# A fourth seven-product quad at the head of the first down trip of every chunk, with its weight forms prepared in the last up trip

A Trainium2 kernel in raw Bass, reviewed for correctness before it was run.

## The reference

~~~python
import jax, jax.numpy as jnp
from jax import lax
import numpy as np
D_MODEL = 2048
BATCH = 1
SEQ = 256
DEPTH = 1
CONF_WIDTH = D_MODEL // 2
CONF_KERNEL = 31
SCONV_WIDTH = D_MODEL // 2
SCONV_KERNEL = 3
HEAD_DIM = 64
N_Q_HEADS = (D_MODEL // 2) // HEAD_DIM
N_KV_HEADS = 4
Q_WIDTH = N_Q_HEADS * HEAD_DIM
KV_WIDTH = N_KV_HEADS * HEAD_DIM
WINDOW = 128
BLOCK = 128
N_BRANCH = 3
D_FF = 4 * D_MODEL
RMS_EPS = 1e-6
LN_EPS = 1e-5
IN_SPLITS = (CONF_WIDTH, CONF_WIDTH,
             SCONV_WIDTH, SCONV_WIDTH, SCONV_WIDTH,
             Q_WIDTH, KV_WIDTH, KV_WIDTH,
             N_BRANCH * D_MODEL)
IN_WIDTH = sum(IN_SPLITS)
kernel_name = "hybrid_conformer_shortconv_swa_sink_block"
def rmsnorm(x, g):
    xf = x.astype(jnp.float32)
    y = xf * lax.rsqrt(jnp.mean(xf * xf, axis=-1, keepdims=True) + RMS_EPS)
    return y.astype(x.dtype) * g
def layernorm(x, g, b):
    xf = x.astype(jnp.float32)
    mu = jnp.mean(xf, axis=-1, keepdims=True)
    var = jnp.mean(jnp.square(xf - mu), axis=-1, keepdims=True)
    y = (xf - mu) * lax.rsqrt(var + LN_EPS)
    return y.astype(x.dtype) * g + b
def causal_depthwise_conv(x, w):
    k, c = w.shape
    return lax.conv_general_dilated(
        x, w[:, None, :].astype(x.dtype), window_strides=(1,),
        padding=((k - 1, 0),), dimension_numbers=("NWC", "WIO", "NWC"),
        feature_group_count=c)
def split_columns(u):
    outs, start = [], 0
    for width in IN_SPLITS:
        outs.append(u[..., start:start + width])
        start += width
    return outs
def sliding_window_sink_attention(q, k, v, sinks):
    b, s, _ = q.shape
    nb = s // BLOCK
    grp = N_Q_HEADS // N_KV_HEADS
    qb = q.reshape(b, nb, BLOCK, N_KV_HEADS, grp, HEAD_DIM)
    def band(t):
        t = t.reshape(b, s, N_KV_HEADS, HEAD_DIM)
        prev = jnp.pad(t, ((0, 0), (BLOCK, 0), (0, 0), (0, 0)))[:, :s]
        prev = prev.reshape(b, nb, BLOCK, N_KV_HEADS, HEAD_DIM)
        cur = t.reshape(b, nb, BLOCK, N_KV_HEADS, HEAD_DIM)
        return jnp.concatenate([prev, cur], axis=2)
    kb, vb = band(k), band(v)
    scores = jnp.einsum("bnqhgd,bnkhd->bnhgqk", qb, kb,
                        preferred_element_type=jnp.float32) * (HEAD_DIM ** -0.5)
    blk = jnp.arange(nb)
    qpos = blk[:, None, None] * BLOCK + jnp.arange(BLOCK)[None, :, None]
    kpos = (blk[:, None, None] - 1) * BLOCK + jnp.arange(2 * BLOCK)[None, None, :]
    diff = qpos - kpos
    valid = (diff >= 0) & (diff < WINDOW) & (kpos >= 0)
    scores = jnp.where(valid[None, :, None, None], scores, -jnp.inf)
    sink = sinks.astype(jnp.float32).reshape(1, 1, N_KV_HEADS, grp, 1, 1)
    m = jnp.maximum(jnp.max(scores, axis=-1, keepdims=True), sink)
    p = jnp.exp(scores - m)
    denom = jnp.sum(p, axis=-1, keepdims=True) + jnp.exp(sink - m)
    probs = (p / denom).astype(v.dtype)
    out = jnp.einsum("bnhgqk,bnkhd->bnqhgd", probs, vb)
    return out.reshape(b, s, Q_WIDTH)
def setup_inputs(seed: int = 0) -> dict:
    key = jax.random.key(seed)
    ks = jax.random.split(key, 20)
    f32 = jnp.float32
    def nrm(k, shape, scale):
        return jax.random.normal(k, shape, f32) * scale
    return {
        "x": nrm(ks[0], (BATCH, SEQ, D_MODEL), 1.0),
        "norm_mix_g": 1.0 + nrm(ks[1], (DEPTH, D_MODEL), 0.02),
        "w_in": nrm(ks[2], (DEPTH, D_MODEL, IN_WIDTH), D_MODEL ** -0.5),
        "gate_b": nrm(ks[3], (DEPTH, N_BRANCH, D_MODEL), 0.02),
        "conf_dw": nrm(ks[4], (DEPTH, CONF_KERNEL, CONF_WIDTH), CONF_KERNEL ** -0.5),
        "conf_ln_g": 1.0 + nrm(ks[5], (DEPTH, CONF_WIDTH), 0.02),
        "conf_ln_b": nrm(ks[6], (DEPTH, CONF_WIDTH), 0.02),
        "w_conf_out": nrm(ks[7], (DEPTH, CONF_WIDTH, D_MODEL), CONF_WIDTH ** -0.5),
        "sconv_w": nrm(ks[8], (DEPTH, SCONV_KERNEL, SCONV_WIDTH), SCONV_KERNEL ** -0.5),
        "w_sconv_out": nrm(ks[9], (DEPTH, SCONV_WIDTH, D_MODEL), SCONV_WIDTH ** -0.5),
        "sinks": nrm(ks[10], (DEPTH, N_Q_HEADS), 0.5),
        "w_attn_out": nrm(ks[11], (DEPTH, Q_WIDTH, D_MODEL), Q_WIDTH ** -0.5),
        "w_mix_out": nrm(ks[12], (DEPTH, D_MODEL, D_MODEL), D_MODEL ** -0.5),
        "norm_ffn_g": 1.0 + nrm(ks[13], (DEPTH, D_MODEL), 0.02),
        "w_up": nrm(ks[14], (DEPTH, D_MODEL, D_FF), D_MODEL ** -0.5),
        "w_down": nrm(ks[15], (DEPTH, D_FF, D_MODEL), D_FF ** -0.5),
        "final_g": 1.0 + nrm(ks[16], (D_MODEL,), 0.02),
    }
def reference(x, norm_mix_g, w_in, gate_b, conf_dw, conf_ln_g, conf_ln_b, w_conf_out,
              sconv_w, w_sconv_out, sinks, w_attn_out, w_mix_out, norm_ffn_g,
              w_up, w_down, final_g):
    b, s, d = x.shape
    for l in range(DEPTH):
        h = rmsnorm(x, norm_mix_g[l])
        u = h @ w_in[l]
        a_val, a_gate, b_gate, c_gate, b_h, q, k, v, g = split_columns(u)
        a = a_val * jax.nn.sigmoid(a_gate)
        a = causal_depthwise_conv(a, conf_dw[l])
        a = jax.nn.silu(layernorm(a, conf_ln_g[l], conf_ln_b[l]))
        y_a = a @ w_conf_out[l]
        sc = causal_depthwise_conv(c_gate * b_h, sconv_w[l])
        y_b = (b_gate * sc) @ w_sconv_out[l]
        y_c = sliding_window_sink_attention(q, k, v, sinks[l]) @ w_attn_out[l]
        gates = jax.nn.sigmoid(g.reshape(b, s, N_BRANCH, d) + gate_b[l])
        merged = gates[:, :, 0] * y_a + gates[:, :, 1] * y_b + gates[:, :, 2] * y_c
        x = x + merged @ w_mix_out[l]
        h = rmsnorm(x, norm_ffn_g[l])
        x = x + jnp.square(jax.nn.relu(h @ w_up[l])) @ w_down[l]
    return rmsnorm(x, final_g)
_drawn_inputs = setup_inputs
def setup_inputs(seed=0):
    import zlib
    import numpy as np
    out = dict(_drawn_inputs(seed))
    spreads = {}
    factors = {'norm_mix_g': 2.852,
     'gate_b': 8.0,
     'conf_ln_g': 60.392,
     'conf_ln_b': 64.0,
     'sinks': 64.0,
     'norm_ffn_g': 11.644,
     'final_g': 8.469}
    for name, (base, spread) in spreads.items():
        noise = np.random.default_rng([zlib.crc32(name.encode()), seed]).standard_normal(out[name].shape)
        drawn = base * np.exp(spread * noise) if base else spread * noise
        out[name] = __import__('jax').numpy.asarray(drawn.astype(out[name].dtype))
    for name, factor in factors.items():
        out[name] = (out[name] * factor).astype(out[name].dtype)
    return out
~~~

## The kernel before

This version passed the check below.

Parts that the change does not touch are left out, as marked.

~~~python
import concourse.bass as bass
from concourse import mybir
from contextlib import ExitStack
F32 = mybir.dt.float32
F32R = mybir.dt.float32r
ACT = mybir.ActivationFunctionType
ALU = mybir.AluOpType
AX = mybir.AxisListType
P = 128
D = 2048
SEQ = 256
FF = 4 * D
NT = D // P
W2 = D // 2
HT = W2 // P
TAPS = 31
TAPS3 = 3
HD = 64
HEADS = W2 // HD
KVH = 4
KVW = KVH * HD
BLK = 128
SC = 3 * BLK
MASKED = -3.0e38
RMS_EPS = 1e-6
LN_EPS = 1e-5
COLS = 256
KT = 4
ROWS = KT * P
RING = 4
RAW = 8
LOOKAHEAD = 3
KFULL = D // ROWS
DCOLS = 512
DKT = KT * COLS // DCOLS
DROWS = DKT * P
KDOWN = D // DROWS
NBLK = D // DCOLS
C_AVAL, C_AGATE = 0, W2
C_B, C_C, C_BH = 2 * W2, 3 * W2, 4 * W2
C_Q, C_K, C_V = 5 * W2, 6 * W2, 6 * W2 + KVW
C_G = 6 * W2 + 2 * KVW
PR_G2, PR_G1 = 0, 80
PR_LNG, PR_LNB, PR_W3, PR_DW = 128, 136, 144, 256
PR_A, PR_B = 16, 40
class Phase:
    def __init__(self, name, trips, groups, slab0, group0):
        self.name, self.trips, self.slab0, self.group0 = name, trips, slab0, group0
        self.slabs = []
# ... lines 50 to 61 left out
        ph = phases[name] = Phase(name, trips, groups, s, g)
        s, g = s + trips * ph.nslabs, g + trips * ph.ngroups
    for name, trips, groups in (("up", 4, [KFULL] * 2), ("down", NBLK // 2, [KDOWN] * 2)):
        ph = phases[name] = Phase(name, trips, groups, s, g)
        s, g = s + trips * ph.nslabs, g + trips * ph.ngroups
    return phases
PH = plan()
TOKEN_ROWS = ("B", "C", "A", "mix", "down")
BRANCH = {"A": 0, "B": 1, "C": 2}
ORDER = {"B": 0, "C": 1, "A": 2}
CHUNKS = FF // D
CHUNK_SLABS = sum(PH[name].trips * PH[name].nslabs for name in ("up", "down"))
CHUNK_GROUPS = sum(PH[name].trips * PH[name].ngroups for name in ("up", "down"))
TOTAL = PH["up"].slab0 + CHUNKS * CHUNK_SLABS
PAIR = [(0, 0), (0, 1), (1, 0), (1, 1), (0, 2), (1, 2), (0, 3), (1, 3), (0, 4), (1, 4), (0, 5), (1, 5)]
PAIR_ENDS = {False: [(0, 6), (1, 6), (0, 7), (1, 7)], True: [(0, 6), (0, 7), (1, 6), (1, 7)]}
P_BANK = {"P1": 0, "P6": 1, "P7": 2, "P5": 3}
T1, T3, T2, T4 = range(4)
S1, S2, S3, S4 = range(4)
P_SUMS = 5
MIX_QUADS, GATE_QUADS = 3, 6
H_FORMS, AHEAD_FORMS = 3, 6
def last_trip(ph, c, t):
    return ph.name == "down" and isinstance(c, int) and c == CHUNKS - 1 and isinstance(t, int) and t == ph.trips - 1
def order_of(ph, c, t):
    if ph.name == "A":
        return [(n, i, KDOWN) for n, i in PAIR + PAIR_ENDS[False]] + ph.slabs[16:]
    if not (ph.name == "down" or ph.name == "mix" and t == 0):
        return ph.slabs
    return [(n, i, KDOWN) for n, i in PAIR + PAIR_ENDS[last_trip(ph, c, t)]]
def quads(ph, c, t):
    if ph.name == "A" or ph.name == "mix" and t == 0:
        return (6, 10, 14)
    if ph.name != "down":
        return ()
    return (6,) if last_trip(ph, c, t) else (6, 10, 14)
def quad_of(ph, c, t, k):
    at = quads(ph, c, t).index(k)
    if ph.name == "A":
        return t * 3 + at
    return GATE_QUADS + at if ph.name == "mix" else c * (3 * PH["down"].trips) + t * 3 + (at + GATE_QUADS + MIX_QUADS)
def pair_of(ph, c, t):
    if ph.name == "A":
        return t
    return 2 if ph.name == "mix" else c * PH["down"].trips + (t + 3)
def paired(ph, c, t):
    return bool(quads(ph, c, t)) and not last_trip(ph, c, t)
def trip_behind(ph, c, t):
    if ph.name in ("mix", "down") and t:
        return ph, c, t - 1
    if ph.name == "up" and isinstance(t, int) and not (isinstance(c, int) and c == 0):
        return PH["down"], c - 1, PH["down"].trips - 1
    return None
CONV_SHORT = dict(enumerate([2, 2, 2, 1, 2, 2, 2, 0, 1, 1, 1, 0]))
CONV_B = dict(enumerate([1, 1, 2, 1, 0, 2, 2, 1, 1, 1, 2, 1]))
AT = {"scores": 2, "top": (2, 3), "exp": (3, 4), "norm": (4, 5), "transpose": 7, "copy": 7, "values": 9,
      "out": (10, 11)}
TAPS_SHORT, TAPS_B = sum(CONV_SHORT.values()), sum(CONV_B.values())
assert TAPS_SHORT + TAPS_B == TAPS
MERGED_AT = {("A", 1, 2): 0, ("A", 1, 4): 1, ("A", 1, 22): 2, ("mix", 0, 2): 3}
FORMS_HI = {("C", 3, 10): 0, ("A", 0, 1): 1, ("A", 0, 8): 2, ("A", 1, 18): 3, ("mix", 0, 0): 4, ("mix", 0, 3): 5}
FORMS_LO = {("C", 3, 11): 0, ("A", 0, 2): 1, ("A", 0, 9): 2, ("A", 1, 19): 3, ("mix", 0, 1): 4, ("mix", 0, 4): 5}
H_SUMS = {("C", 3, 9): 0, ("A", 0, 0): 1, ("A", 0, 7): 2}
MIX_AT = (4, 6, 10)
MIX_SQ = (5, 6, 7, 15)
def step_of(table, ph, t, k):
    return table.get((ph.name, t, k)) if isinstance(t, int) else None
X_PARTS = ((0, 256), (256, 512), (512, 1024), (1024, 1536), (1536, 2048))
WARM = 6
WARM_GAP = 6
def walk(eng, body):
    def loop(name, c=0, first=0):
        with eng.Fori(first, PH[name].trips) as t:
            body(PH[name], c, t)
    body(PH["glu"], 0, 0)
    loop("glu", first=1)
    for t in range(PH["short"].trips):
        body(PH["short"], 0, t)
    body(PH["kv"], 0, 0)
    for t in range(PH["q"].trips):
        body(PH["q"], 0, t)
    body("v tokens", 0, 0)
    for t in range(PH["B"].trips):
        body(PH["B"], 0, t)
    for t in range(PH["C"].trips):
        body(PH["C"], 0, t)
    for t in range(PH["A"].trips):
        body(PH["A"], 0, t)
    for t in range(PH["mix"].trips):
        body(PH["mix"], 0, t)
    def chunk(c):
        body(PH["up"], c, 0)
        loop("up", c, first=1)
        for t in range(PH["down"].trips):
            body(PH["down"], c, t)
    chunk(0)
    with eng.Fori(1, CHUNKS - 1) as c:
        chunk(c)
    chunk(CHUNKS - 1)
def slab_of(ph, c, t, k):
    return ph.slab0 + k + t * ph.nslabs + c * CHUNK_SLABS
def raw_slot(ph, t, k):
    return (k + (t * ph.nslabs if ph.nslabs % RAW else 0)) % RAW
def group_of(ph, c, t, n):
    return ph.group0 + n + t * ph.ngroups + c * CHUNK_GROUPS
def copies(ph, c, t, n):
    return group_of(ph, 0, t, n) + 1 if ph.name != "up" else PH["B"].group0 + n + (t + c * ph.trips) * ph.ngroups + 1
def build(nc, x, norm_mix_g, w_in, gate_b, conf_dw, conf_ln_g, conf_ln_b, w_conf_out, sconv_w,
# ... lines 170 to 173 left out
    with ctx:
        def sb(name, shape, dt=F32):
            return ctx.enter_context(nc.sbuf_tensor(name, shape, dt))
        def sem(name):
            return ctx.enter_context(nc.semaphore(name))
# ... lines 179 to 185 left out
        PADL = TAPS - 1
        GLU_AT = HT * 2 * SEQ
        CONV_AT = GLU_AT + HT * (PADL + SEQ)
        REGION = CONV_AT + HT * SEQ
        region = sb("region", [P, REGION])
        def view(name, whole, offset, shape, dt=F32):
            return nc.alloc_sbuf_tensor_at(name, shape, dt, offset=nc.lookup_mloc(whole).addr + 4 * offset)
        z_c = view("z_c", region, 0, [P, HT, 2, SEQ], F32R)
# ... lines 194 to 251 left out
        acc = ctx.enter_context(nc.psum_tensor("acc", [P, 8, 512], F32))
# ... lines 253 to 312 left out
        def _(sp):
# ... lines 314 to 316 left out
            def load_slab(ph, c, t, k):
# ... lines 318 to 340 left out
                if not (isinstance(s, int) and s < RAW):
                    sp.wait_ge(lo_done, s - (RAW - 1))
                if ph.name in TOKEN_ROWS:
                    sp.dma_start(wide_rows(w_raw[:, slot]), w[bass.ds(row, DROWS), bass.ds(col, DCOLS)]
# ... lines 345 to 348 left out
            def trip(ph, c, t):
                if ph == "v tokens":
                    return
                for k in range(ph.nslabs):
# ... lines 353 to 357 left out
                    if ph.name == "q" and k == 5 and t == 0:
                        sp.wait_ge(evac_done, PH["kv"].group0 + 1)
                        for half in range(2):
                            for odd in range(2):
# ... lines 362 to 364 left out
                    if ph.name in ("B", "C") and k == 8:
                        if ph.name == "B" and t == 0:
                            sp.wait_ge(evac_done, PH["kv"].group0)
                        else:
                            sp.wait_ge(evac_done, group_of(ph, c, t, 0) - 1)
                        load_bias(ph, t, bias_row)
                    if ph.name == "A" and k == 8:
                        if t == 0:
                            sp.wait_ge(evac_done, ph.group0 - 1)
                        else:
                            sp.wait_ge(g_bias, 4 * t)
                        load_bias(ph, 2 * t, bias_row)
                        load_bias(ph, 2 * t + 1, bias_y)
                    if ph.name == "down" and isinstance(c, int) and c == CHUNKS - 1 and t == 0 and k == 10:
                        sp.wait_ge(slab_used, slab_of(ph, c, 0, 0))
                        rows(gf_row[:, :], final_g[None, :].to_broadcast((P, D)), gf_in)
            def load_bias(ph, t, row):
# ... lines 382 to 397 left out
            for i in range(4):
                b, cols = i // 2, slice((i % 2) * W2, (i % 2 + 1) * W2)
                sp.wait_ge(scaled[i], 1)
                sp.dma_start(out[0][b * P:(b + 1) * P, cols], yg_tok[:, b, cols]).then_inc(stored, 16)
            sp.wait_ge(stored, 64)
        @block.gpsimd
        def _(pool):
# ... lines 405 to 413 left out
                                   fill=MASKED, base=0, pattern=[[-1, BLK]], channel_multiplier=1).then_inc(consts, 1)
            pool.affine_select(out=mask[:, BLK:2 * BLK], in_=mask[:, BLK:2 * BLK], compare_op=ALU.is_ge,
                               fill=MASKED, base=-1, pattern=[[1, BLK]], channel_multiplier=-1).then_inc(consts, 1)
        @block.scalar
        def _(act):
            def hi(ph, c, t, k):
                s = slab_of(ph, c, t, k)
                if isinstance(s, int) and s + LOOKAHEAD >= TOTAL:
                    return
                ahead = k + LOOKAHEAD
                raw = raw_slot(ph, t, ahead)
                act.wait_ge(raw_full[raw], raw_count(ph, c, t, ahead))
                if not (isinstance(s, int) and s == 0):
                    act.wait_ge(slab_used, s)
                q = ahead % RING
                if ahead - 1 in quads(ph, c, t):
                    act.activation(half_rows(w_hi[:, q], 1), half_rows(w_raw[:, raw], 1), ACT.Copy).then_inc(hi_done, 1)
                else:
                    act.activation(w_hi[:, q], w_raw[:, raw], ACT.Copy).then_inc(hi_done, 1)
            def forms_hi(ph, c, t, k):
                if k + 2 in quads(ph, c, t):
                    act.wait_ge(t_raw, quad_of(ph, c, t, k + 2) * 2 + 2)
                    act.activation(forms_of(ph)[:, 0, 2:4, :], w_sums[:, 2:4, :], ACT.Copy).then_inc(t_hi, 1)
                if k + 1 in quads(ph, c, t):
                    act.activation(forms_of(ph)[:, 0, 0:2, :], w_sums[:, 0:2, :], ACT.Copy).then_inc(t_hi, 1)
            def first_product(ph, c, t, k):
                if ph.name != "A" or t:
                    act.wait_ge(p_sum, P_SUMS * pair_of(ph, c, t))
                if ph.name == "A":
                    act.wait_ge(f_raw, 2 * (3 + t))
                    act.wait_ge(f_one, 2 * (3 + t))
                act.wait_ge(slab_used, slab_of(ph, c, t, k))
                act.activation((gate_part if ph.name == "A" else p_part)[:, :], acc[:, P_BANK["P1"], :], ACT.Copy).then_inc(p_one, 1)
            def y_squared(b, j, count):
                if count:
                    act.wait_ge(y_sq, count)
                act.activation(y_square[:, :], y_tok[:, b, j * DCOLS:(j + 1) * DCOLS], ACT.Square,
                               accum_out=part_sq[:, 1, b, j:j + 1]).then_inc(y_sq, 1)
            def closing_squares():
# ... lines 453 to 514 left out
            LN = {30: (ln_square, 0), 31: (ln_square, 1), 36: (ln_root,), 39: (ln_sigmoid, 0), 41: (ln_sigmoid, 1),
                  43: (ln_hi, 0), 44: (ln_hi, 1)}
            def merged_hi(j):
                for m in range(4):
# ... lines 519 to 521 left out
                    if m == 2 and j:
                        act.wait_ge(f_one, 2 * (j + H_FORMS - 1))
                        act.wait_ge(f_raw, 2 * (j + H_FORMS - 1))
                        act.wait_ge(p_sum, P_SUMS * min(j, 2))
                        act.activation(pair[1][:, :, :].rearrange("p e n -> p (e n)"), acc[:, tile // 2 % 4, :],
                                       ACT.Copy).then_inc(m_f, 1)
# ... lines 528 to 550 left out
            def trip(ph, c, t):
                if ph == "v tokens":
                    return
                for k in range(ph.nslabs):
# ... lines 555 to 563 left out
                    if ph.name == "B":
                        if k == 0:
                            act.wait_ge(evac_done, PH["q"].group0 + 4)
                            act.activation(q_now[:, :, :], q_t[:, bass.ds(t * 2, 2), :], ACT.Copy,
                                           scale=float(HD) ** -0.5).then_inc(q_ready, 1)
# ... lines 569 to 582 left out
                    if ends and ph.name not in TOKEN_ROWS:
                        act.wait_ge(slab_used, slab_of(ph, c, t, k) + 1)
                        if not (isinstance(g, int) and g == 0):
                            act.wait_ge(half_sum, g)
                        b = bank(ph, n)
                        act.activation(second[:, :, :], acc[:, b:b + 2, SEQ:], ACT.Copy).then_inc(half_copied, 1)
                    if ph.name == "glu":
                        if ends and n == 1:
                            act.wait_ge(evac_done, g + 1)
                            act.activation(gate[:, :, :], pair[1][:, :, :], ACT.Sigmoid).then_inc(glu_sig, 1)
                    if ph.name == "short" and ends and n == 2:
# ... lines 594 to 608 left out
                    if ph.name == "mix" and t and k in MIX_SQ:
                        j = MIX_SQ.index(k)
                        if j < 2:
                            act.wait_ge(p_sum, 3 * P_SUMS)
                        else:
                            act.wait_ge(half_sum, g + 1)
                            act.wait_ge(evac_done, g + 1)
                        for b in range(2):
                            if j or b:
# ... lines 618 to 620 left out
                    if ph.name == "up":
# ... lines 622 to 625 left out
                        if ends:
# ... lines 627 to 629 left out
                            if n:
                                act.wait_ge(f_raw, c * 8 + t * 2 + (2 * AHEAD_FORMS + 2))
                                act.activation(a_forms[:, bass.ds(t, 1), 0, :, :].rearrange("p o f n -> p (o f n)"),
                                               pair[2][:, :, :].rearrange("p e n -> p (e n)"), ACT.Copy).then_inc(f_hi, 1)
                    if last_trip(ph, c, t):
                        if k in (3, 4):
                            act.wait_ge(p_sum, P_SUMS * pair_of(ph, c, t))
                            for b in range(2):
                                y_squared(b, k - 3, 2 * (k - 3) + b)
                        if k == 12:
                            closing_squares()
            walk(act, trip)
            act.wait_ge(rstd3, 2)
            act.wait_ge(y_gain, 2 * NBLK)
            act.activation(yg_tok[:, 1, W2:], yg_tok[:, 1, W2:], ACT.Copy, scale=tok_stat[:, 2, 1:2]).then_inc(scaled[3], 1)
        @block.vector
        def _(dve):
            def lo(ph, c, t, k):
                s = slab_of(ph, c, t, k)
                if isinstance(s, int) and s + LOOKAHEAD >= TOTAL:
                    return
                q, raw = (k + LOOKAHEAD) % RING, raw_slot(ph, t, k + LOOKAHEAD)
                dve.wait_ge(hi_done, s + (LOOKAHEAD + 1))
                if k + LOOKAHEAD - 1 in quads(ph, c, t):
                    dve.tensor_tensor(half_rows(w_lo[:, q], 1), half_rows(w_raw[:, raw], 1),
                                      half_rows(w_hi[:, q], 1).bitcast(F32), ALU.subtract).then_inc(lo_done, 1)
                else:
                    dve.tensor_tensor(w_lo[:, q], w_raw[:, raw], w_hi[:, q].bitcast(F32), ALU.subtract).then_inc(lo_done, 1)
            def forms_first(ph, c, t, k):
                x, y = raw_slot(ph, t, k), raw_slot(ph, t, k + 1)
                quad = quad_of(ph, c, t, k)
                if not (isinstance(quad, int) and quad == 0):
                    dve.wait_ge(t_lo, quad * 2)
                dve.wait_ge(raw_full[x], raw_count(ph, c, t, k))
                dve.wait_ge(raw_full[y], raw_count(ph, c, t, k + 1))
                left = w_raw[:, x:x + 2, 0:2, :].rearrange("p s k b -> p s (k b)")
                dve.tensor_tensor(w_sums[:, T1:T3 + 1, :], wide_rows(w_raw[:, y]), left, ALU.subtract).then_inc(t_raw, 1)
            def forms_second(ph, c, t, k):
                x, y = raw_slot(ph, t, k), raw_slot(ph, t, k + 1)
                quad = quad_of(ph, c, t, k)
                dve.wait_ge(t_raw, quad * 2 + 1)
                dve.tensor_tensor(w_sums[:, T2, :], half_rows(w_raw[:, y], 1), w_sums[:, T1, :],
                                  ALU.subtract).then_inc(t_two, 1)
                dve.wait_ge(t_two, quad + 1)
                dve.tensor_tensor(w_sums[:, T4, :], half_rows(w_raw[:, x], 1), w_sums[:, T2, :],
                                  ALU.subtract).then_inc(t_raw, 1)
            def forms_lo(ph, c, t, k, part):
                dve.wait_ge(t_hi, quad_of(ph, c, t, k) * 2 + part + 1)
                two = slice(2, 4) if part == 0 else slice(0, 2)
                dve.tensor_tensor(forms_of(ph)[:, 1, two, :], w_sums[:, two, :], forms_of(ph)[:, 0, two, :].bitcast(F32),
                                  ALU.subtract).then_inc(t_lo, 1)
            def token_sums(ph, c, t):
                base = P_SUMS * pair_of(ph, c, t)
# ... lines 683 to 687 left out
                read, count = (p_last, 1) if last else (half_sum, 2)
                dve.wait_ge(p_one, pair_of(ph, c, t) + 1)
                dve.wait_ge(slab_used, slab_of(ph, c, t, quads(ph, c, t)[-1] + 1) + 1)
                if not last:
                    dve.wait_ge(evac_done, g + 1)
                dve.tensor_tensor(y_tok[:, 0, cols[0]], p_part[:, :], y_tok[:, 0, cols[0]], ALU.add).then_inc(read, count)
                if not last:
                    dve.wait_ge(evac_done, g + 2)
                dve.tensor_tensor(y_tok[:, :, cols[1]], both512(p5), y_tok[:, :, cols[1]], ALU.add).then_inc(p_sum, 1)
                dve.wait_ge(read, 1 if last else g + 2)
                dve.tensor_tensor(p_part[:, :], p6, p_part[:, :], ALU.add).then_inc(p_sum, 1)
                dve.wait_ge(p_sum, base + 2)
                dve.tensor_tensor(y_tok[:, 0, cols[1]], p_part[:, :], y_tok[:, 0, cols[1]], ALU.add).then_inc(p_sum, 1)
                dve.wait_ge(p_sum, base + 3)
                dve.tensor_tensor(p_part[:, :], p7, p_part[:, :], ALU.add).then_inc(p_sum, 1)
                dve.wait_ge(p_sum, base + 4)
                dve.tensor_tensor(rows2, both512(p_part[:, :]), rows2, ALU.add).then_inc(p_sum, 1)
            def corner_sums(ph, c, t):
                for n in range(2):
                    cols = bass.ds(t * 2 * DCOLS + n * DCOLS, DCOLS)
                    dve.wait_ge(c_full, pair_of(ph, c, t) * 2 + (n + 1))
                    dve.tensor_tensor(y_tok[:, :, cols], acc[:, 4 + 2 * n:6 + 2 * n, :], y_tok[:, :, cols],
                                      ALU.add).then_inc(evac_done, 1)
            def a_sums(made):
                first, second_k = (pair[1][:, e, 0:P] for e in range(2))
                third, fourth = (pair[1][:, e, P:SEQ] for e in range(2))
                form = [pair[2][:, f // 2, f % 2 * P:(f % 2 + 1) * P] for f in range(4)]
                if not (isinstance(made, int) and made == 0):
                    dve.wait_ge(f_lo, made)
                dve.tensor_tensor(form[S1], third, fourth, ALU.add).then_inc(f_one, 1)
                dve.tensor_tensor(form[S3], first, third, ALU.subtract).then_inc(f_raw, 1)
                dve.wait_ge(f_one, made * 2 + 1)
                dve.tensor_tensor(form[S2], form[S1], first, ALU.subtract).then_inc(f_one, 1)
                dve.wait_ge(f_one, made * 2 + 2)
                dve.tensor_tensor(form[S4], second_k, form[S2], ALU.subtract).then_inc(f_raw, 1)
            def a_forms_lo(made, hi_part, lo_part):
                dve.wait_ge(f_hi, made + 1)
                dve.tensor_tensor(lo_part, pair[2][:, :, :].rearrange("p e n -> p (e n)"), hi_part.bitcast(F32),
                                  ALU.subtract).then_inc(f_lo, 1)
            def forms_lo_of(made):
                a_forms_lo(made, *((h_forms, mix_forms)[made // 3][:, made % 3, h, :, :].rearrange("p f n -> p (f n)")
# ... lines 729 to 738 left out
            def gate_sums(t, step):
# ... lines 740 to 742 left out
                if step == 0:
                    dve.wait_ge(p_one, t + 1)
                    dve.wait_ge(evac_done, PH["A"].group0 + 4 * t + 2)
                    dve.wait_ge(slab_used, slab_of(PH["A"], 0, t, 15) + 1)
                    dve.tensor_tensor(gates_x[:, 0, :], gate_part[:, :], gates_x[:, 0, :], ALU.add).then_inc(g_add, 1)
                    dve.tensor_tensor(gates_y[:, :, :], both512(p5), gates_y[:, :, :], ALU.add).then_inc(p_sum, 1)
# ... lines 749 to 902 left out
            LN = {24: (ln_sum, 0), 25: (ln_sum, 1), 28: (ln_center, 0), 30: (ln_center, 1), 32: (ln_sum2, 0),
# ... lines 904 to 929 left out
            def final_block(c, t):
                def columns(n):
                    return slice((2 + n) * DCOLS, (3 + n) * DCOLS)
                def add(b, n):
                    if b:
                        dve.wait_ge(slab_used, slab_of(PH["down"], c, t, 13 + 2 * n) + 1)
                    else:
                        dve.wait_ge(half_ready, n + 1)
# ... lines 938 to 952 left out
                def scale(b, half):
                    part = slice(half * W2, (half + 1) * W2)
                    dve.tensor_scalar(yg_tok[:, b, part], yg_tok[:, b, part], tok_stat[:, 2, b:b + 1], None,
                                      ALU.mult).then_inc(scaled[2 * b + half], 1)
                dve.wait_ge(p_sum, P_SUMS * (pair_of(PH["down"], c, t) + 1))
                add(0, 0)
                gain(0, 0)
# ... lines 960 to 974 left out
            def trip(ph, c, t):
# ... lines 976 to 979 left out
                for k in range(ph.nslabs):
                    if ph.name == "B":
                        for p in range(2):
                            if k == AT["norm"][p]:
                                normalise(t, p)
                        if k == 0:
                            dve.wait_ge(v_copied, 1)
                            dve.wait_ge(consts, 5)
                            dve.tensor_copy(v_now[:, :, :], v_tok[:, :, bass.ds(t * HD, HD)]).then_inc(v_ready, 1)
                        taps_b(t, k, 0)
                    if ph.name == "glu" and isinstance(t, int) and t == 0 and k == 4:
                        dve.wait_ge(root1, 1)
                        dve.reciprocal(mix_stat[:, 3, :], mix_stat[:, 2, :]).then_inc(inv1, 1)
                        dve.wait_ge(inv1, 1)
                        spread_diagonal(diag1)
                    if k + 3 in quads(ph, c, t):
                        forms_second(ph, c, t, k + 3)
                    if k == 15 and paired(ph, c, t) and ph.name != "A":
                        corner_sums(ph, c, t)
                    lo(ph, c, t, k)
                    if k == 0 and trip_behind(ph, c, t):
                        token_sums(*trip_behind(ph, c, t))
                    if k + 4 in quads(ph, c, t):
                        forms_first(ph, c, t, k + 4)
                    if k + 2 in quads(ph, c, t):
                        forms_lo(ph, c, t, k + 2, 0)
                    if k + 1 in quads(ph, c, t):
                        forms_lo(ph, c, t, k + 1, 1)
                    n, i, size = order_of(ph, c, t)[k]
                    s, g, ends = slab_of(ph, c, t, k), group_of(ph, c, t, n), i == size - 1
                    if ph.name == "down" and not last_trip(ph, c, t):
                        continue
                    if last_trip(ph, c, t):
                        if k == 8:
                            token_sums(ph, c, t)
                        if k in (9, 10):
                            dve.wait_ge(p_sum, P_SUMS * pair_of(ph, c, t))
                            gains(k - 9)
                        if k == 12:
                            final_block(c, t)
                        continue
                    if ph.name == "glu" and isinstance(t, int) and t == 0:
                        if k == 1:
# ... lines 1023 to 1078 left out
                    if ph.name == "short":
# ... lines 1080 to 1085 left out
                        if k in (8, 9, 10):
                            m = k - 8
                            for e in range(2):
                                src = gated[:, e, m:m + SEQ]
                                w = par[:, bass.ds(t * 2 + (PR_W3 + m * HT + e), 1)]
                                if m == 0:
                                    dve.wait_ge(gated_done, t + 1)
                                    dve.tensor_scalar(pair[1][:, e, :], src, w, None, ALU.mult).then_inc(short_step, 1)
                                else:
                                    dve.wait_ge(short_step, t * 6 + (2 * (m - 1) + e + 1))
# ... lines 1096 to 1150 left out
                    elif ph.name in BRANCH:
                        cols = bass.ds(t * DCOLS, DCOLS)
                        for b, done in ((0, half_sum), (1, evac_done)):
# ... lines 1154 to 1157 left out
                            else:
# ... lines 1159 to 1163 left out
                                dve.wait_ge(done, g + 1)
                                dve.tensor_tensor(m, m, product[:, :], ALU.add).then_inc(m_sum, 1)
                    elif ph.name == "up":
                        j = t * 2 + n
                        total(pair[n][:, :, :], both(rstd))
                        dve.wait_ge(evac_done, g + 1)
                        dve.scalar_tensor_tensor(pair[n][:, :, :], pair[n][:, :, :], 0.0, pair[n][:, :, :], ALU.max,
                                                 ALU.mult).then_inc(hid_f, 1)
# ... lines 1172 to 1189 left out
        def _(pe):
            def products(ph, c, t, k, act_hl):
                n, i, size = ph.slabs[k]
                s, g, q = slab_of(ph, c, t, k), group_of(ph, c, t, n), k % RING
                pe.wait_ge(lo_done, s + 1)
                if i == 0 and not (isinstance(g, int) and g < 2):
                    pe.wait_ge(evac_done, g - 1)
                b = bank(ph, n)
                for a in range(KT):
# ... lines 1199 to 1212 left out
                    else:
                        for m in range(2):
                            pe.matmul(*narrow[m], start=False, stop=False)
                        for m in range(2):
                            last = pe.matmul(*wide[m], start=False, stop=final)
                last.then_inc(slab_used, 1)
            def products_as(ph, c, t, k, act_hl):
                n, i, size = order_of(ph, c, t)[k]
                s, g, q = slab_of(ph, c, t, k), group_of(ph, c, t, n), k % RING
                pe.wait_ge(lo_done, s + 1)
                if i == 0:
                    pe.wait_ge(evac_done, g - 1)
                b = bank(ph, n)
                hi, lo = wide_rows(w_hi[:, q]), wide_rows(w_lo[:, q])
                order = [(a, m) for a in range(DKT) for m in range(2)]
                for a, m in order:
                    kt = i * DKT + a
                    first, final = kt == 0, kt == size * DKT - 1
                    if paired(ph, c, t) and n < 2:
                        final = (n, i, a, m) == (1, KDOWN - 2, DKT - 1, 1)
                    h_h, h_l = (act_hl[:, kt, h, m * P:(m + 1) * P] for h in range(2))
                    pe.matmul(acc[:, b + m, :], h_h, hi[:, a, :], start=first, stop=False)
                    pe.matmul(acc[:, b + m, :], h_h, lo[:, a, :], start=False, stop=False)
                    last = pe.matmul(acc[:, b + m, :], h_l, hi[:, a, :], start=False, stop=final)
                last.then_inc(slab_used, 1)
            def closing_slabs(ph, c, t):
                for m in range(2):
                    for k in range(12, 16):
                        n, i, size = order_of(ph, c, t)[k]
                        s, q = slab_of(ph, c, t, k), k % RING
                        hi, lo = wide_rows(w_hi[:, q]), wide_rows(w_lo[:, q])
                        if m == 0:
                            pe.wait_ge(lo_done, s + 1)
                            pe.wait_ge(hid_lo, c * 8 + (i + 1))
                        for a in range(DKT):
                            kt = i * DKT + a
# ... lines 1249 to 1253 left out
                        if m:
                            last.then_inc(slab_used, 1)
                        elif i == size - 1:
                            last.then_inc(half_ready, 1)
            def products_quad(ph, c, t, k):
# ... lines 1259 to 1261 left out
                w_x, w_y = k % RING, (k + 1) % RING
                stored = i // 2 if ph.name == "down" else i // 2 - 1
                forms = {"A": h_forms, "mix": mix_forms, "down": a_forms}[ph.name]
                def whole(b, kt):
                    return [(h_hl if ph.name == "A" else m_hl)[:, kt, h, b * P:(b + 1) * P] for h in range(2)]
                def form(f):
                    return [forms[:, stored, h, f, :] for h in range(2)]
                def loaded(slot, a):
                    return half_rows(w_hi[:, slot], a), half_rows(w_lo[:, slot], a)
                def summed(f):
                    return forms_of(ph)[:, 0, f, :], forms_of(ph)[:, 1, f, :]
                def product(at, rows, columns, start, stop):
                    pe.matmul(acc[:, at, :], rows[0], columns[0], start=start, stop=False)
                    pe.matmul(acc[:, at, :], rows[0], columns[1], start=False, stop=False)
                    return pe.matmul(acc[:, at, :], rows[1], columns[0], start=False, stop=stop)
                pe.wait_ge(lo_done, s + 1)
                product(4, whole(0, 2 * i + 1), loaded(w_x, 1), False, closing)
                pe.wait_ge(t_lo, quad * 2 + 1)
                last = product(5, whole(1, 2 * i + 1), summed(T4), False, closing)
                if closing:
                    last.then_inc(c_full, 1)
                pe.wait_ge(lo_done, s + 2)
                pe.wait_ge(f_lo, c * 4 + (stored + 1 + {"A": 0, "mix": H_FORMS, "down": AHEAD_FORMS}[ph.name]))
                last = product(6, form(S4), loaded(w_y, 1), False, closing)
                if closing:
                    last.then_inc(c_full, 1)
                if first and ph.name == "mix":
                    pe.wait_ge(m_lo, NT)
                elif first and ph.name == "A":
                    pe.wait_ge(*((m_lo, NT // 2) if t else (evac_done, ph.group0)))
                elif first:
                    pe.wait_ge(p_sum, pair_of(ph, c, t) * P_SUMS)
                product(P_BANK["P1"], whole(0, 2 * i), loaded(w_x, 0), first, final).then_inc(slab_used, 1)
                product(P_BANK["P6"], form(S2), summed(T2), first, final)
                pe.wait_ge(t_lo, quad * 2 + 2)
                product(P_BANK["P7"], form(S3), summed(T3), first, final)
                product(P_BANK["P5"], form(S1), summed(T1), first, final).then_inc(slab_used, 1)
            def transposed(dst, src):
                return pe.transpose(dst, src, ident[0:src.shape[0], 0:src.shape[0]])
            def sum_over_partitions(src_done, value, done):
                pe.wait_ge(src_done, value)
                pe.matmul(aux[2][:, 0:SEQ], ones[:, :], stat[:, :], start=True, stop=True).then_inc(done, 1)
            pe.wait_ge(consts, 2)
            pe.wait_ge(rows_g_in, 16)
# ... lines 1306 to 1360 left out
            OPERAND = {"B": z_ba, "C": z_c, "A": z_ba}
            def trip(ph, c, t):
                if ph == "v tokens":
                    pe.wait_ge(evac_done, PH["kv"].group0 + 2)
                    for b in range(2):
                        for e in range(2):
# ... lines 1367 to 1463 left out
_INS = ["x", "norm_mix_g", "w_in", "gate_b", "conf_dw", "conf_ln_g", "conf_ln_b", "w_conf_out", "sconv_w",
        "w_sconv_out", "sinks", "w_attn_out", "w_mix_out", "norm_ffn_g", "w_up", "w_down", "final_g"]
def kernel(**inputs):
# ... lines 1467 to 1471 left out
    for name in _INS:
        a = np.ascontiguousarray(inputs[name])
        arrays[f"in_{name}"] = a
        args.append(nc.dram_tensor(f"in_{name}", a.shape, mybir.dt.from_np(a.dtype), kind="ExternalInput").ap())
    args.append(nc.dram_tensor("out_y", (1, SEQ, D), F32, kind="ExternalOutput").ap())
# ... lines 1477 to 1480 left out
~~~

## The change

The first down trip of each chunk already folds three pairs of weight slabs into seven-product quads. This change folds a fourth, the slabs with row block 1, and places it at the head of the trip by way of `EARLY`, so that TensorE does seven products there in place of eight. The sums and hi/lo forms of that quad's weights are prepared during the last up trip. That trip is therefore peeled off the loop in `walk`, and `quad_at` looks across the phase boundary. Quad numbering becomes seven per chunk, and the early quad opens banks 0 to 6 itself, leaving bank 7 to the ordinary slab.

~~~diff
--- before.py
+++ after.py
@@ -73,8 +73,9 @@
 CHUNK_SLABS = sum(PH[name].trips * PH[name].nslabs for name in ("up", "down"))
 CHUNK_GROUPS = sum(PH[name].trips * PH[name].ngroups for name in ("up", "down"))
 TOTAL = PH["up"].slab0 + CHUNKS * CHUNK_SLABS
 PAIR = [(0, 0), (0, 1), (1, 0), (1, 1), (0, 2), (1, 2), (0, 3), (1, 3), (0, 4), (1, 4), (0, 5), (1, 5)]
+EARLY = [(0, 1), (1, 1), (0, 0), (1, 0)]
 PAIR_ENDS = {False: [(0, 6), (1, 6), (0, 7), (1, 7)], True: [(0, 6), (0, 7), (1, 6), (1, 7)]}
 P_BANK = {"P1": 0, "P6": 1, "P7": 2, "P5": 3}
 T1, T3, T2, T4 = range(4)
 S1, S2, S3, S4 = range(4)
@@ -87,20 +88,28 @@
     if ph.name == "A":
         return [(n, i, KDOWN) for n, i in PAIR + PAIR_ENDS[False]] + ph.slabs[16:]
     if not (ph.name == "down" or ph.name == "mix" and t == 0):
         return ph.slabs
+    if ph.name == "down" and t == 0:
+        return [(n, i, KDOWN) for n, i in EARLY + PAIR[4:] + PAIR_ENDS[False]]
     return [(n, i, KDOWN) for n, i in PAIR + PAIR_ENDS[last_trip(ph, c, t)]]
 def quads(ph, c, t):
     if ph.name == "A" or ph.name == "mix" and t == 0:
         return (6, 10, 14)
     if ph.name != "down":
         return ()
+    if t == 0:
+        return (0, 6, 10, 14)
     return (6,) if last_trip(ph, c, t) else (6, 10, 14)
+def quad_at(ph, c, t, k):
+    if k >= ph.nslabs and ph.name == "up" and isinstance(t, int) and t == ph.trips - 1:
+        ph, t, k = PH["down"], 0, k - ph.nslabs
+    return (ph, c, t, k) if k in quads(ph, c, t) else None
 def quad_of(ph, c, t, k):
     at = quads(ph, c, t).index(k)
     if ph.name == "A":
         return t * 3 + at
-    return GATE_QUADS + at if ph.name == "mix" else c * (3 * PH["down"].trips) + t * 3 + (at + GATE_QUADS + MIX_QUADS)
+    return GATE_QUADS + at if ph.name == "mix" else c * 7 + t * 4 + (at + GATE_QUADS + MIX_QUADS)
 def pair_of(ph, c, t):
     if ph.name == "A":
         return t
     return 2 if ph.name == "mix" else c * PH["down"].trips + (t + 3)
@@ -129,10 +138,10 @@
 X_PARTS = ((0, 256), (256, 512), (512, 1024), (1024, 1536), (1536, 2048))
 WARM = 6
 WARM_GAP = 6
 def walk(eng, body):
-    def loop(name, c=0, first=0):
-        with eng.Fori(first, PH[name].trips) as t:
+    def loop(name, c=0, first=0, last=0):
+        with eng.Fori(first, PH[name].trips - last) as t:
             body(PH[name], c, t)
     body(PH["glu"], 0, 0)
     loop("glu", first=1)
     for t in range(PH["short"].trips):
@@ -150,9 +159,10 @@
     for t in range(PH["mix"].trips):
         body(PH["mix"], 0, t)
     def chunk(c):
         body(PH["up"], c, 0)
-        loop("up", c, first=1)
+        loop("up", c, first=1, last=1)
+        body(PH["up"], c, PH["up"].trips - 1)
         for t in range(PH["down"].trips):
             body(PH["down"], c, t)
     chunk(0)
     with eng.Fori(1, CHUNKS - 1) as c:
@@ -425,17 +435,17 @@
                 act.wait_ge(raw_full[raw], raw_count(ph, c, t, ahead))
                 if not (isinstance(s, int) and s == 0):
                     act.wait_ge(slab_used, s)
                 q = ahead % RING
-                if ahead - 1 in quads(ph, c, t):
+                if quad_at(ph, c, t, ahead - 1):
                     act.activation(half_rows(w_hi[:, q], 1), half_rows(w_raw[:, raw], 1), ACT.Copy).then_inc(hi_done, 1)
                 else:
                     act.activation(w_hi[:, q], w_raw[:, raw], ACT.Copy).then_inc(hi_done, 1)
             def forms_hi(ph, c, t, k):
-                if k + 2 in quads(ph, c, t):
-                    act.wait_ge(t_raw, quad_of(ph, c, t, k + 2) * 2 + 2)
+                if quad_at(ph, c, t, k + 2):
+                    act.wait_ge(t_raw, quad_of(*quad_at(ph, c, t, k + 2)) * 2 + 2)
                     act.activation(forms_of(ph)[:, 0, 2:4, :], w_sums[:, 2:4, :], ACT.Copy).then_inc(t_hi, 1)
-                if k + 1 in quads(ph, c, t):
+                if quad_at(ph, c, t, k + 1):
                     act.activation(forms_of(ph)[:, 0, 0:2, :], w_sums[:, 0:2, :], ACT.Copy).then_inc(t_hi, 1)
             def first_product(ph, c, t, k):
                 if ph.name != "A" or t:
                     act.wait_ge(p_sum, P_SUMS * pair_of(ph, c, t))
@@ -649,9 +659,9 @@
                 if isinstance(s, int) and s + LOOKAHEAD >= TOTAL:
                     return
                 q, raw = (k + LOOKAHEAD) % RING, raw_slot(ph, t, k + LOOKAHEAD)
                 dve.wait_ge(hi_done, s + (LOOKAHEAD + 1))
-                if k + LOOKAHEAD - 1 in quads(ph, c, t):
+                if quad_at(ph, c, t, k + LOOKAHEAD - 1):
                     dve.tensor_tensor(half_rows(w_lo[:, q], 1), half_rows(w_raw[:, raw], 1),
                                       half_rows(w_hi[:, q], 1).bitcast(F32), ALU.subtract).then_inc(lo_done, 1)
                 else:
                     dve.tensor_tensor(w_lo[:, q], w_raw[:, raw], w_hi[:, q].bitcast(F32), ALU.subtract).then_inc(lo_done, 1)
@@ -991,21 +1001,21 @@
                         dve.wait_ge(root1, 1)
                         dve.reciprocal(mix_stat[:, 3, :], mix_stat[:, 2, :]).then_inc(inv1, 1)
                         dve.wait_ge(inv1, 1)
                         spread_diagonal(diag1)
-                    if k + 3 in quads(ph, c, t):
-                        forms_second(ph, c, t, k + 3)
+                    if quad_at(ph, c, t, k + 3):
+                        forms_second(*quad_at(ph, c, t, k + 3))
                     if k == 15 and paired(ph, c, t) and ph.name != "A":
                         corner_sums(ph, c, t)
                     lo(ph, c, t, k)
                     if k == 0 and trip_behind(ph, c, t):
                         token_sums(*trip_behind(ph, c, t))
-                    if k + 4 in quads(ph, c, t):
-                        forms_first(ph, c, t, k + 4)
-                    if k + 2 in quads(ph, c, t):
-                        forms_lo(ph, c, t, k + 2, 0)
-                    if k + 1 in quads(ph, c, t):
-                        forms_lo(ph, c, t, k + 1, 1)
+                    if quad_at(ph, c, t, k + 4):
+                        forms_first(*quad_at(ph, c, t, k + 4))
+                    if quad_at(ph, c, t, k + 2):
+                        forms_lo(*quad_at(ph, c, t, k + 2), 0)
+                    if quad_at(ph, c, t, k + 1):
+                        forms_lo(*quad_at(ph, c, t, k + 1), 1)
                     n, i, size = order_of(ph, c, t)[k]
                     s, g, ends = slab_of(ph, c, t, k), group_of(ph, c, t, n), i == size - 1
                     if ph.name == "down" and not last_trip(ph, c, t):
                         continue
@@ -1229,8 +1239,10 @@
                     kt = i * DKT + a
                     first, final = kt == 0, kt == size * DKT - 1
                     if paired(ph, c, t) and n < 2:
                         final = (n, i, a, m) == (1, KDOWN - 2, DKT - 1, 1)
+                    if 0 in quads(ph, c, t):
+                        first = first and (n, m) == (1, 1)
                     h_h, h_l = (act_hl[:, kt, h, m * P:(m + 1) * P] for h in range(2))
                     pe.matmul(acc[:, b + m, :], h_h, hi[:, a, :], start=first, stop=False)
                     pe.matmul(acc[:, b + m, :], h_h, lo[:, a, :], start=False, stop=False)
                     last = pe.matmul(acc[:, b + m, :], h_l, hi[:, a, :], start=False, stop=final)
@@ -1273,8 +1285,23 @@
                 def product(at, rows, columns, start, stop):
                     pe.matmul(acc[:, at, :], rows[0], columns[0], start=start, stop=False)
                     pe.matmul(acc[:, at, :], rows[0], columns[1], start=False, stop=False)
                     return pe.matmul(acc[:, at, :], rows[1], columns[0], start=False, stop=stop)
+                if k == 0:
+                    pe.wait_ge(lo_done, s + 2)
+                    pe.wait_ge(t_lo, quad * 2 + 2)
+                    pe.wait_ge(f_lo, c * 4 + (stored + 1 + AHEAD_FORMS))
+                    pe.wait_ge(p_sum, pair_of(ph, c, t) * P_SUMS)
+                    product(P_BANK["P6"], form(S2), summed(T2), True, False)
+                    product(P_BANK["P7"], form(S3), summed(T3), True, False)
+                    product(P_BANK["P5"], form(S1), summed(T1), True, False)
+                    product(P_BANK["P1"], whole(0, 2 * i), loaded(w_x, 0), True, False)
+                    pe.wait_ge(evac_done, group_of(ph, c, t, 0) - 1)
+                    product(4, whole(0, 2 * i + 1), loaded(w_x, 1), True, False).then_inc(slab_used, 1)
+                    product(5, whole(1, 2 * i + 1), summed(T4), True, False)
+                    pe.wait_ge(evac_done, group_of(ph, c, t, 1) - 1)
+                    product(6, form(S4), loaded(w_y, 1), True, False).then_inc(slab_used, 1)
+                    return
                 pe.wait_ge(lo_done, s + 1)
                 product(4, whole(0, 2 * i + 1), loaded(w_x, 1), False, closing)
                 pe.wait_ge(t_lo, quad * 2 + 1)
                 last = product(5, whole(1, 2 * i + 1), summed(T4), False, closing)
~~~

## The check

The check is the build for the chip, then a run in the instruction-level simulator with its race detector on. The run must end, and the outputs must be finite and agree with the reference within bounds. The ways it can end:

A. it passes
B. a data race: two accesses to the same memory (SBUF, PSUM or DRAM) that nothing orders, a PSUM bank conflict among them
C. a semaphore race: a wait that different increments can meet, or an increment or clear that is not ordered with a wait and can change what the wait sees
D. deadlock or hang: instructions wait on each other for ever, whether the build finds the cycle, the simulator stops, or the run times out
E. NaN or inf turns up in an output or on the way
F. wrong values: finite, but they differ from the reference by more than the check allows
G. a read of memory that was never written or still holds another tile's data, or an access out of bounds
H. the build refuses the kernel: no space, an operand or instruction that the hardware rules do not allow, or a check of the builder such as low-precision accumulation
I. the chip stops the program with an error

## The review, before the run

**Quad numbering.** `c * 7 + t * 4 + at + 9` gives 0..3 for trip 0 and 4..6 for trip 1 of a chunk, so it has no gaps. Each quad adds 2 to `t_raw`, `t_hi` and `t_lo`, and 1 to `t_two`. The first new quad is 9, and `forms_first` waits for `t_lo >= 18`, which is the six A quads plus three mix quads. Safe.

**Raw ring.** The early quad uses slots 0 and 1. Its loads need `lo_done` only for up trip 3, slabs 0 and 1, which is well behind. `forms_second` at k=5 comes before the `lo` that frees slot 0. ACT and DVE both take the half slab at k=6. Safe.

**PSUM starts.** Banks 4, 5 and 6 are started by the quad. `first and (n, m) == (1, 1)` leaves only bank 7 to start at slab (1,0). Banks 4/5 and 6 wait on `evac_done` for their own groups. Banks 0..3 wait on `p_sum`. Safe provided the hidden `first` in `products_quad` comes from `quads(...)[0]`. A literal 6 would clear the early products, since the PSUM page of the Trainium skill says a starting matmul clears the written bits of its whole bank.

**Activation forms.** `stored` = 1 // 2 = 0, and `a_forms[0]` is made in up trip 0. The `f_lo` threshold is `c*4 + 7`. Safe.

**T-form buffers.** ACT's `hi` waits `slab_used >= s` at each step, so quad 0 is read before quad 6's forms overwrite it. `forms_hi` still calls `forms_of(ph)` with `ph` = up, while DVE passes down. This is right only if the hidden `forms_of` treats the two alike.

**Peeling the up loop.** This deserves the least trust. Before, only trip 0 of up had an integer `t`, and `trip_behind` relies on that: `if ph.name == "up" and isinstance(t, int) and not (isinstance(c, int) and c == 0)`. Now `body(PH["up"], c, PH["up"].trips - 1)` passes the integer 3, and `trip_behind` is unchanged. For c = 1, 2, 3 it returns `(down, c-1, 1)` at trip 3 as well.

DVE then runs `if k == 0 and trip_behind(ph, c, t): token_sums(...)` a second time for the same down trip.

Take c=1. `pair_of` is 4 and base is 20, and the first run left `p_sum` at 25. In the second run every wait is already met: `p_one >= 5`, `slab_used`, `evac_done`, `half_sum >= g + 2`, and `p_sum >= 22, 23, 24`. So nothing orders the DVE instructions among themselves:
- `p_part = p6 + p_part` follows the read of `p_part` in the first add with no effective wait.
- `y_tok[:, 0, cols[1]] += p_part` then reads the `p_part` just written, and the `y_tok` columns the P5 add just wrote.

The VectorE page of the Trainium skill says the pipeline drain does not make a same-engine read-after-write safe. The kernel itself places a semaphore wait at each of these steps.

The surplus increments spread the damage. `half_sum` runs 2 ahead, so in up trip 3, n=1, ACT's `act.wait_ge(half_sum, g)` passes before DVE has consumed `second` for n=0. ACT's copy and DVE's read of `second` are then unordered. `p_sum` runs 5 ahead, so the waits inside `token_sums(down, 1, 0)` are vacuous too.

The values would also be wrong: `p_part` already holds P1+P6+P7, and banks 1 to 3 still hold the old products, so they are added to `y_tok` twice. The race detector should speak before the comparison. Every wait is `wait_ge` and increments only increase, so no hang follows. Chunk 0 is excluded by the `c == 0` test, so the first fault comes in chunk 1.

Chances: A 3%, B 74%, C 5%, D 3%, E 1%, F 9%, G 2%, H 3%, I 0%.

Forecast: B

## The result

The version failed with a data race.

~~~text
RaceCondition: Single-core race (core 0)
READ(p_part_69) without proper synchronization with prior op WRITE(p_part_69) which is DVE instruction #1249, but this READ is only synchronized with DVE instructions through #1243.
Prior Instruction I-6751 : DVE TensorTensor wait:S[half_sum]>=R[DVE_tmp_6443] out=[dt.float32@p_part_69_set:[[512, 128], [1, 512]]] in=[dt.float32@acc_set+512:[[4096, 128], [1, 512]], dt.float32@p_part_69_set:[[512, 128], [1, 512]]] op=AluOpType.add  update:S[p_sum]++1
Current Instruction I-6753 : DVE TensorTensor wait:S[p_sum]>=R[DVE_tmp_6453] out=[dt.float32@y_tok_set+1536:[[4096, 128], [1, 512]]] in=[dt.float32@p_part_69_set:[[512, 128], [1, 512]], dt.float32@y_tok_set+1536:[[4096, 128], [1, 512]]] op=AluOpType.add  update:S[p_sum]++1
~~~

## The repair

A later version passed the same check. Against the failing version:

~~~diff
--- before.py
+++ after.py
@@ -112,19 +112,19 @@
 def pair_of(ph, c, t):
     if ph.name == "A":
         return t
     return 2 if ph.name == "mix" else c * PH["down"].trips + (t + 3)
 def paired(ph, c, t):
     return bool(quads(ph, c, t)) and not last_trip(ph, c, t)
 def trip_behind(ph, c, t):
     if ph.name in ("mix", "down") and t:
         return ph, c, t - 1
-    if ph.name == "up" and isinstance(t, int) and not (isinstance(c, int) and c == 0):
+    if ph.name == "up" and isinstance(t, int) and t == 0 and not (isinstance(c, int) and c == 0):
         return PH["down"], c - 1, PH["down"].trips - 1
     return None
 CONV_SHORT = dict(enumerate([2, 2, 2, 1, 2, 2, 2, 0, 1, 1, 1, 0]))
 CONV_B = dict(enumerate([1, 1, 2, 1, 0, 2, 2, 1, 1, 1, 2, 1]))
 AT = {"scores": 2, "top": (2, 3), "exp": (3, 4), "norm": (4, 5), "transpose": 7, "copy": 7, "values": 9,
       "out": (10, 11)}
 TAPS_SHORT, TAPS_B = sum(CONV_SHORT.values()), sum(CONV_B.values())
 assert TAPS_SHORT + TAPS_B == TAPS
 MERGED_AT = {("A", 1, 2): 0, ("A", 1, 4): 1, ("A", 1, 22): 2, ("mix", 0, 2): 3}
~~~

## Why

The change peels the last up trip out of its loop. `loop("up", c, first=1, last=1)` is followed by `body(PH["up"], c, PH["up"].trips - 1)`, so the body now receives the Python integer 3 for `t`.

`trip_behind` was left as it was: `if ph.name == "up" and isinstance(t, int) and not (isinstance(c, int) and c == 0)`. In the version before, only `body(PH["up"], c, 0)` passed an integer, so `isinstance(t, int)` stood in for "first trip". Now it also accepts trip 3. In chunks 1 to 3, `if k == 0 and trip_behind(ph, c, t)` therefore calls `token_sums` twice for the same finished trip, (down, c-1, 1).

For c = 1, `pair_of` gives 0 * 2 + 1 + 3 = 4, so base is 20. The call at up trip 0 raises `p_sum` from 20 to 25. The call at up trip 3 starts at 25 with the same thresholds.

In that second call the P5 add raises `p_sum` to 26 and `tensor_tensor(p_part[:, :], p6, p_part[:, :], ALU.add)` raises it to 27. The next line, `dve.wait_ge(p_sum, base + 2)`, asks for 22, which the first call had already met. So the wait does not cover the write of `p_part`, and the following add reads it.

The tool names this pair:
- The prior instruction reads `acc_set+512`, which is bank 1 (P6), and writes `p_part`. It waits on `half_sum`, so this is the branch that is not the last trip.
- The current instruction reads `p_part` and updates `y_tok_set+1536`. Column 1536 is 1 * 2 * 512 + 512, the second column block of a trip 1, if `cols` follows the formula printed in `corner_sums`.
- Its wait is on `p_sum`, and the tool finds it synchronised only through DVE #1243, while the write is #1249.

The repair is one condition, `t == 0`. It restricts the deferred call to the first up trip of a chunk. Each pair then contributes exactly 5 to `p_sum` again, and `base + 2` can be reached only by the P6 write it is meant to cover. This cures the fault: it removes the second execution, its repeated additions and its surplus increments. It does not merely order the two accesses. No other line differs between the failing and the repaired version, so the early quad, its numbering, its bank starts and its weight forms stood as changed when the check passed.

The message does not state the chunk or up trip. In execution order the c = 1, trip 3 call is the first with stale thresholds. After it `p_sum` stays at least 5 ahead, so the `p_sum` waits of later calls are vacuous too. Wrong values from the repeated additions follow from reading the code. Whether the surplus in `half_sum` also gives a race on `second` depends on what ACT waits for in the left-out lines of the up trip. No run shows either.

## On a chip

Harm is likely on a chip. The Trainium skill's VectorE page reports that, with no semaphore between two consecutive VectorE instructions, a copy of the tail of the tile that the first one wrote read its last columns stale. The reader here starts at the first column of `p_part`, a case the page does not measure. Apart from timing, the code adds `p_part`, which still holds a finished trip's sum, into `y_tok` a second time, so the values should be wrong even if every access landed in order; that was not run.

## The review in hindsight

The forecast was right, and so was the cause. The deciding step was to ask which code used the type of `t` as a signal. The review noted that "only trip 0 of up had an integer `t`", that the peeled trip now passes 3, and that `trip_behind` is unchanged. It then put numbers on the second call, with base 20 against `p_sum` already at 25. Its second bullet, the `y_tok` add that reads the `p_part` just written, is the pair the tool reported.

Two statements went further than the printed code allows. One is that banks 1 to 3 "still hold the old products": it needs the banks that the up phase uses, and the body of `bank(ph, n)` is left out. The other is that ACT's copy and DVE's read of `second` are unordered: left-out ACT lines of the up trip may hold a wait that orders them. The forecast did not depend on either.

The two conditions left open, the hidden `first` in `products_quad` and the hidden `forms_of`, did no harm in the checked run: the repaired version passed without any change there.

## What to carry to other kernels

When a trip is peeled off a loop, its index turns from a loop register into a Python integer. Search for every `isinstance(t, int)` and every table keyed by `t`, and ask what each one now selects. A deferred step guarded in this way may run twice. A step that runs twice against the same absolute `wait_ge` thresholds finds them already met, so the ordering they gave it vanishes and the failure can appear as a race. Count the increments per trip against the base formula after any change to the loop structure.
